# A change to a kernel

A Trainium2 kernel in Tile. Each change is traced through the code before it is run; then its result is given, and at the end why.

## The reference

~~~python
import numpy as np
def setup_inputs():
    B, S, D = (16, 2048, 1024)
    return {'x': np.random.randn(B, S, D).astype(np.float32), 'w': np.random.randn(D, D).astype(np.float32), 'decay': (0.9 * np.random.rand(D) + 0.05).astype(np.float32)}
def reference(x, w, decay):
    B, S, D = x.shape
    xw = x @ w
    out = np.zeros_like(xw)
    out[:, 0, :] = xw[:, 0, :].copy()
    for t in range(1, S):
        out[:, t, :] = decay[None, :] * out[:, t - 1, :] + xw[:, t, :]
    return out.astype(np.float32)
import numpy as _np_drawn
_drawn = setup_inputs
def setup_inputs():
    _np_drawn.random.seed(47498954)
    return _drawn()
~~~

## The kernel

This version passes the check below.

~~~python
import dataclasses
from contextlib import ExitStack
import concourse.bass as bass
import concourse.tile as tile
from concourse import mybir
from concourse._compat import with_exitstack
from concourse.masks import make_identity
FP32 = mybir.dt.float32
BF16 = mybir.dt.bfloat16
ALU = mybir.AluOpType
def _ap(ap_obj: bass.AP, new_ap, extra_offset=0):
    return dataclasses.replace(
        ap_obj,
        ap=[list(p) for p in new_ap],
        offset=ap_obj.offset + extra_offset,
    )
@with_exitstack
def kernel_body(
    ctx: ExitStack,
    tc: tile.TileContext,
    x: bass.AP,
    w: bass.AP,
    decay: bass.AP,
    out: bass.AP,
):
    nc = tc.nc
    pin = tc.keep_in_program_order
    B, S, D = x.shape
    assert w.shape == (D, D)
    NQ = 4
    P = 32
    CQ = D // NQ
    K = CQ // P
    M = K // 2
    TL = 512
    NJ = TL // P
    NC = S // TL
    R = K // 2
    CH = D // 2
    CR = CH // NQ
    const = ctx.enter_context(tc.tile_pool(name="const", bufs=1))
    sb = ctx.enter_context(tc.tile_pool(name="sb", bufs=1))
    psp = ctx.enter_context(tc.tile_pool(name="psp", bufs=1, space=bass.MemoryType.PSUM))
    turns = {}
    def ring(pool, name, count, shape, dtype=FP32):
        i = turns[name] = turns.get(name, -1) + 1
        return pool.tile(shape, dtype, name=f"{name}{i % count}")
    def quad(q):
        return slice(q * P, (q + 1) * P)
    chunks = [(b, c * TL) for b in range(B) for c in range(NC)]
    nch = len(chunks)
    groups = [[c, c + 1] for c in range(0, nch, 2)]
    for g in groups:
        assert chunks[g[0]][0] == chunks[g[1]][0]
    dec = const.tile([128, K], FP32, name="dec")
    squares = [const.tile([128, K], FP32, name="squares")]
    wsb = const.tile([128, K, K, NQ, P], BF16, name="wsb")
    wcols = wsb.rearrange("p k (h r) q i -> p k h q r i", h=2)
    def ot_tile(nj):
        return ring(sb, "ot", 4, [128, nj, CR])
    xb_of = {}
    xw_of = {}
    xt_of = {}
    def load(c, q, j0=0, j1=NJ):
        b, t0 = chunks[c]
        if c not in xb_of:
            xb_of[c] = ring(sb, "xb", 3, [128, NJ, CQ], BF16)
        pin(nc.gpsimd.dma_start(
            out=xb_of[c][quad(q), j0:j1],
            in_=_ap(x, [[D, P], [P * D, j1 - j0], [1, CQ]],
                    (b * S + t0 + j0 * P) * D + q * CQ)))
    def turn(c, j0=0, j1=NJ, m0=0, m1=M):
        if c not in xw_of:
            xw_of[c] = ring(sb, "xw", 2, [128, M, NJ, P, 2], BF16)
        src = xb_of[c][:, j0:j1].rearrange("p j c -> p (j c)").bitcast(FP32)
        dst = xw_of[c].rearrange("p m j i e -> p (m j i e)").bitcast(FP32)
        pin(nc.vector.transpose(
            out=dst.rearrange("p (m j i) -> p j m i", m=M, i=P)[:, j0:j1, m0:m1],
            in_=src.rearrange("p (j m c) -> p j m c", m=M, c=P)[:, :, m0:m1]))
    def part(c, copy, m0, m1, j0=0, j1=NJ):
        if c not in xt_of:
            xt_of[c] = ring(sb, "xt", 5, [128, M, 2, TL], BF16)
        src = xw_of[c][:, m0:m1, j0:j1].rearrange("p m j i e -> p m e (j i)")
        pin(copy(out=xt_of[c][:, m0:m1, :, j0 * P:j1 * P], in_=src))
    def matmul(ps, n, k, xt, t0=0, t1=TL, start=0, pairs=None):
        if pairs is None:
            rhs = xt[:, k // 2, k % 2, t0:t1]
        else:
            rhs = pairs[:, k // 2, t0 // P:t1 // P, :, k % 2].rearrange("p j i -> p (j i)")
        lhs = wsb[:, k, n].rearrange("p q i -> p (q i)")
        return pin(nc.tensor.matmul(
            out=ps[:, t0 % ps.shape[1]:][:, 0:t1 - t0],
            lhsT=lhs,
            rhs=rhs,
            start=(k == 0 and t0 == start),
            stop=(k == K - 1),
        ))
    last = {}
    class Tile:
        def __init__(self, g, n, ps, outlets):
            self.b, self.t0 = chunks[g[0]]
            self.T = TL * len(g)
            self.n, self.ps, self.outlets = n, ps, outlets
            self.paired = n % R != R - 1
            if len(tiles) in flips or len(tiles) - len(slots) in flips:
                self.paired = not self.paired
            self.turn = len(tiles)
            self.lot = sum(t.paired for t in tiles)
            self.prev = None if self.t0 == 0 else last[n]
            if self.t0 + self.T < S:
                last[n] = const.tile([128, 1], FP32, name=f"keep{n}", bufs=2)
                self.keep = last[n]
            else:
                self.keep = None
        @property
        def so(self):
            if not hasattr(self, "held"):
                self.held = sb.tile([128, 2 * TL + 2], FP32, name=f"so{self.turn % 4}")
            return self.held
        def decayed(self, *srcs):
            h = ring(sb, "h", 4, [128, TL])[:, 0:self.T // 2]
            size = self.T // 2 // len(srcs)
            for i, src in enumerate(srcs):
                pin(nc.scalar.activation(
                    out=h[:, i * size:(i + 1) * size], in_=src,
                    func=mybir.ActivationFunctionType.Copy,
                    scale=dec[:, self.n:self.n + 1]))
            return h
        def parts(self):
            return self.ps if isinstance(self.ps, tuple) else (self.ps,)
        def pair(self):
            if self.paired:
                self.copy()
                self.odd()
                self.zero()
                self.join()
        def copy(self):
            self.xs = sb.tile([128, 2 * TL], FP32, name=f"xs{self.lot % 3}")[:, 0:self.T]
            size = self.T // len(self.parts())
            for i, ps in enumerate(self.parts()):
                pin(nc.scalar.copy(out=self.xs[:, i * size:(i + 1) * size], in_=ps))
        def odd(self):
            size = self.T // len(self.parts())
            self.g = self.decayed(*[ps[:, 0:size:2] for ps in self.parts()])
        def zero(self):
            if self.prev is None:
                pin(nc.gpsimd.memset(self.so[:, 1:2], 0.0))
            else:
                pin(nc.scalar.copy(out=self.so[:, 1:2], in_=self.prev))
        def join(self):
            odds = self.xs[:, 1:self.T:2]
            pin(nc.gpsimd.tensor_tensor(out=odds, in0=self.g, in1=odds, op=ALU.add))
        def scan(self):
            T, n, so = self.T, self.n, self.so
            if self.paired:
                pin(nc.vector.tensor_tensor_scan(
                    out=so[:, 3:T + 2:2],
                    data0=squares[-1][:, n:n + 1].to_broadcast([128, T // 2]),
                    data1=self.xs[:, 1:T:2],
                    initial=0.0 if self.prev is None else self.prev,
                    op0=ALU.mult,
                    op1=ALU.add,
                ))
            else:
                size = T // len(self.parts())
                for i, ps in enumerate(self.parts()):
                    self.run(ps, i * size, size)
        def run(self, ps, t, size):
            n, so = self.n, self.so
            if t:
                before = so[:, t + 1:t + 2]
            else:
                before = 0.0 if self.prev is None else self.prev
            return pin(nc.vector.tensor_tensor_scan(
                out=so[:, t + 2:t + 2 + size],
                data0=dec[:, n:n + 1].to_broadcast([128, size]),
                data1=ps,
                initial=before,
                op0=ALU.mult,
                op1=ALU.add,
            ))
        def scan_half(self, half):
            size = self.T // 2
            self.run(self.ps[half], half * size, size)
        def complete(self):
            if self.paired:
                self.even()
                self.fill()
            if self.keep is not None:
                self.save()
        def even(self):
            self.h = self.decayed(self.so[:, 1:self.T + 1:2])
        def late(self, half):
            size = self.T // 2
            t = half * size
            h = ring(sb, "h", 4, [128, TL])[:, 0:size // 2]
            pin(nc.scalar.activation(
                out=h, in_=self.so[:, t + 1:t + size + 1:2],
                func=mybir.ActivationFunctionType.Copy,
                scale=dec[:, self.n:self.n + 1]))
            pin(nc.gpsimd.tensor_tensor(
                out=self.so[:, t + 2:t + size + 2:2], in0=h,
                in1=self.xs[:, t:t + size:2], op=ALU.add))
        def fill(self):
            T = self.T
            pin(nc.gpsimd.tensor_tensor(
                out=self.so[:, 2:T + 2:2], in0=self.h, in1=self.xs[:, 0:T:2], op=ALU.add))
        def save(self):
            pin(nc.scalar.copy(out=self.keep, in_=self.so[:, self.T + 1:self.T + 2]))
        def back(self, half=None):
            n, c0 = self.n, self.n % R * P
            for outlet in self.outlets:
                if half not in (None, outlet.half):
                    continue
                t0, nj = outlet.t0, outlet.nj
                pin(nc.vector.transpose(
                    out=outlet.ot[:, :, c0:c0 + P],
                    in_=self.so[:, 2 + t0:2 + t0 + nj * P].rearrange(
                        "p (i t) -> p i t", t=P)))
                outlet.missing.remove(n)
                if not outlet.missing:
                    outlet.store(self.b, self.t0)
    class Outlet:
        def __init__(self, ns, nj, half=0, queues=(nc.sync,), pieces=1):
            self.pieces = pieces
            self.ns, self.missing, self.half = ns, set(ns), half
            self.nj, self.t0, self.queues = nj, half * nj * P, queues
            self.ot = ot_tile(nj)
        def store(self, b, t0):
            n0 = self.ns[0]
            c0 = n0 % R * P
            size = len(self.ns) * P
            nj = self.nj // self.pieces
            for j in range(0, self.nj, nj):
                for i, q in enumerate((0, 2, 1, 3)):
                    pin(self.queues[i % len(self.queues)].dma_start(
                        out=_ap(out, [[D, P], [P * D, nj], [1, size]],
                                (b * S + t0 + self.t0 + j * P) * D
                                + n0 // R * CH + q * CR + c0),
                        in_=self.ot[quad(q), j:j + nj, c0:c0 + size]))
    room = [ot_tile(2 * NJ).rearrange("p j c -> p (j c)") for _ in range(2)]
    size = M * CH
    stage = {(0, 0): room[0][:, 0:size],
             (0, 1): room[0][:, size:size * 3 // 2].bitcast(BF16),
             (1, 0): room[1][:, 0:size // 2].bitcast(BF16),
             (1, 1): room[1][:, size // 2:size].bitcast(BF16)}
    def load_w(queues, h, e):
        for i, q in enumerate((0, 2, 1, 3)):
            pin(queues[i % len(queues)].dma_start(
                out=stage[h, e][quad(q)].rearrange("p (m d) -> p m d", m=M),
                in_=_ap(w, [[2 * D, P], [2 * P * D, M], [1, CH]],
                        (q * CQ + e) * D + h * CH)))
    def settle(h, e, m, copy, r0=0, r1=R):
        src = stage[h, e][:, m * CH:(m + 1) * CH]
        pin(copy(out=wcols[:, 2 * m + e, h][:, :, r0:r1],
                 in_=src.rearrange("p (q r i) -> p q r i", q=NQ, r=R)[:, :, r0:r1]))
    wide = const.tile([128, TL], FP32, name="wide")
    idle = wide[:, 0:TL // 2].bitcast(BF16)
    spare = ring(psp, "spare", 1, [128, TL])
    rows = const.tile([128, 2, P], FP32, name="rows")
    seed = const.tile([128, 128], FP32, name="seed")
    load_w((nc.sync, nc.scalar), 0, 0)
    pin(nc.vector.memset(wide, 0.0))
    pin(nc.vector.memset(seed, 0.0))
    pin(nc.scalar.copy(out=seed[:, 0:1], in_=wide[:, 0:1]))
    gate = const.tile([128, 128], BF16, name="gate")
    pin(nc.vector.memset(gate, 0.0))
    def spin(count, by, on):
        for _ in range(count):
            pin(nc.tensor.matmul(out=spare, lhsT=by, rhs=on, start=True, stop=True))
    spin(5, seed, wide)
    H = NJ // 2
    cuts = (((0, H + 2), (H + 2, NJ)), ((0, H), (H, NJ)))
    cols = const.tile([128, 2, P], FP32, name="cols")
    def load_half(i):
        for q in range(NQ):
            load(i // 2, q, *cuts[i // 2][i % 2])
    def spin_on(q):
        pin(nc.scalar.copy(out=gate[quad(q), 0:1], in_=xb_of[0][quad(q), 0, 0:1]))
        spin(1, gate, idle)
    def load_part(i):
        load_w((nc.gpsimd,), *((0, 1), (1, 0), (1, 1))[i])
    def part_one(i, copy):
        part(i // 8, copy, i % 4, i % 4 + 1, *cuts[i // 8][i // 4 % 2])
    def settle_one(i, copy, *heads):
        settle(i // 8, i // 4 % 2, i % 4, copy, *heads)
    def await_settled(i):
        mark = const.tile([128, 1], BF16, name=f"mark{i}")
        h, e, m = i // 8, i // 4 % 2, i % 4
        pin(nc.gpsimd.tensor_copy(out=mark, in_=wsb[:, 2 * m + e, h * R, 0, 0:1]))
    def load_decays(i):
        pin(nc.vector.memset(rows, 0.0))
        for q in range(NQ):
            pin(nc.sync.dma_start(
                out=rows[q * P:q * P + R],
                in_=_ap(decay, [[P, R], [CH, 2], [1, P]], q * CR)))
    def decays(i):
        pin(nc.vector.transpose(out=cols, in_=rows))
        pin(nc.vector.tensor_copy(
            out=dec.rearrange("p (h r) -> p h r", h=2), in_=cols[:, :, 0:R]))
        square(0)
    def square(i):
        pin(nc.vector.tensor_tensor(
            out=squares[-1][:, 0:K], in0=dec, in1=dec, op=ALU.mult))
    def square_again(i):
        squares.append(ring(psp, "spare1", 1, [128, TL]))
        pin(nc.scalar.copy(out=squares[1][:, 0:K], in_=squares[0]))
    ident = const.tile([128, 128], FP32, name="ident")
    def identity(i):
        pin(nc.gpsimd.memset(ident, 0.0))
        pin(nc.gpsimd.affine_select(
            out=ident, in_=ident, compare_op=ALU.not_equal, fill=1.0, base=0,
            pattern=[[-1, 128]], channel_multiplier=1))
    finals = ()
    shared = []
    def bank(name, count):
        return ring(psp, name, count, [128, R, 128])
    def cross(rs, some, where):
        for i in some:
            for r in rs:
                t = 2 + i * 128
                pin(nc.tensor.transpose(
                    out=where[i][:, r], in_=tiles[len(slots) - R + r].so[:, t:t + 128], identity=ident))
    def finale():
        late, both = ring(psp, "ps", 3, [128, TL]), ring(psp, "ps", 3, [128, 2 * TL])
        seven, end = ring(psp, "spare", 1, [128, TL]), ring(psp, "ps", 3, [128, TL])
        shared.append(both[:, 0:TL].rearrange("p (r t) -> p r t", r=R))
        return ((both[:, 0:TL // 2], late[:, TL // 2:TL]),
                (seven[:, 0:TL // 2], (both[:, TL:TL * 5 // 4], end[:, 0:TL // 4])))
    def half_of(n, half, ks=range(K)):
        ps = finals[n % R - 2][half]
        t = half * (TL // 2)
        for k in ks:
            matmul(ps, n, k, xt_of[nch - 1], t, t + TL // 2, t)
    def piece(t0, t1, ks):
        return [matmul(finals[1][1][t0 * 4 // TL - 2], K - 1, k, xt_of[nch - 1], t0, t1, t0)
                for k in ks]
    def scan_piece(t0, t1):
        return tiles[-1].run(finals[1][1][t0 * 4 // TL - 2], t0, t1 - t0)
    def ending(i):
        b, t0 = chunks[-1]
        wides = [ring(sb, *spot, [128, NQ, R, P])
                 for spot in (("xb", 3), ("xb", 3), ("xb", 3), ("h", 4))]
        def take(i, copy, src, r0=0, r1=R):
            return pin(copy(out=wides[i].rearrange("p q r i -> p r q i")[:, r0:r1],
                     in_=src[i][:, r0:r1].rearrange("p r (q i) -> p r q i", q=NQ)))
        def leave(i):
            pin(nc.sync.dma_start(
                out=_ap(out, [[D, 128], [1, CH]], (b * S + t0 + i * 128) * D + CH),
                in_=wides[i].rearrange("p q r i -> p (q r i)")))
        act, dve = nc.scalar.copy, nc.vector.tensor_copy
        top = R - 1
        low = {0: bank("spare1", 1)}
        end = TL * 3 // 4
        def apart(these, those):
            for one in these:
                for other in those:
                    tc.declare_no_dep(one.ins, other.ins, reason="they stand in different banks or columns")
        cross((1, 2, 0), (0,), low)
        piece(TL // 2, end, range(0, 2))
        take(0, act, low, 0, top)
        high = {0: bank("spare", 1)}
        cross((top,), (0,), high)
        take(0, act, high, top)
        leave(0)
        low[1] = shared[0]
        cross((1, 2, 0, top), (1,), low)
        copy = take(1, act, low)
        leave(1)
        apart(piece(TL // 2, end, range(2, K)), [copy])
        apart([scan_piece(TL // 2, end)], [copy])
        piece(end, TL, range(K))
        scan_piece(end, TL)
        low.update({2: bank("ps", 3), 3: bank("spare1", 1)})
        high.update({2: bank("spare", 1), 3: bank("ps", 3)})
        cross((1, 2, 0), (2,), low)
        cross((top,), (2,), high)
        cross((1, 2, 0), (3,), low)
        cross((top,), (3,), high)
        for i in (2, 3):
            one = take(i, act, low, 0, top)
            other = take(i, dve, high, top)
            apart([other], [one])
            leave(i)
    slots = [(g, n) for g in groups[:-1] for n in range(K)]
    slots += [([c], n) for c in groups[-1] for n in range(K)]
    tiles = []
    def turn_and_load(c):
        turn(c)
        if 2 <= c < nch - 3:
            loads.extend((c + 3, q) for q in range(NQ))
    loads = [(c, q) for c in (2, 3, 4) for q in range(NQ)]
    deeds = {
        "P": lambda s: tiles[s % len(slots)].pair(),
        "S": lambda s: tiles[s % len(slots)].scan(),
        "C": lambda s: tiles[s % len(slots)].complete(),
        "B": lambda s: tiles[s % len(slots)].back(),
        "T": turn_and_load,
        "X": lambda c: part(c, nc.scalar.copy, 0, 2),
        "Y": lambda c: part(c, nc.scalar.copy, 2, M),
        "x": lambda c: part(c, nc.vector.tensor_copy, 0, 2),
        "y": lambda c: part(c, nc.vector.tensor_copy, 2, M),
        "W": lambda i: settle_one(i, nc.vector.tensor_copy),
        "w": lambda i: settle_one(i, nc.scalar.copy),
        "M": load_half,
        "U": load_part,
        "Q": lambda i: settle_one(i, nc.vector.tensor_copy, 0, R // 2),
        "q": lambda i: settle_one(i, nc.scalar.copy, R // 2, R),
        "r": await_settled,
        "E": lambda i: turn(i // 8, *cuts[i // 8][i // 4 % 2], i % 4, i % 4 + 1),
        "F": lambda i: part_one(i, nc.vector.tensor_copy),
        "G": lambda i: part_one(i, nc.scalar.copy),
        "K": spin_on,
        "R": load_decays,
        "D": decays,
        "d": square_again,
        "I": identity,
        "V": ending,
        "l": lambda s: tiles[s % len(slots)].late(0),
        "m": lambda s: tiles[s % len(slots)].late(1),
        "p": lambda s: tiles[s % len(slots)].copy(),
        "g": lambda s: tiles[s % len(slots)].odd(),
        "z": lambda s: tiles[s % len(slots)].zero(),
        "j": lambda s: tiles[s % len(slots)].join(),
        "a": lambda s: tiles[s % len(slots)].scan_half(0),
        "b": lambda s: tiles[s % len(slots)].scan_half(1),
        "h": lambda s: tiles[s % len(slots)].even(),
        "c": lambda s: tiles[s % len(slots)].fill(),
        "k": lambda s: tiles[s % len(slots)].save(),
        "A": lambda s: tiles[s % len(slots)].back(0),
        "Z": lambda s: tiles[s % len(slots)].back(1),
        "L": lambda i: load(*loads.pop(0)) if loads else None,
    }
    agenda = {
        -99: "M0 U0 M1 M2 M3 U1 U2 w0 W1 w2 W3 K3 E0 E1 G0 E2 G1 E3 F2 G3 Q4 q4 W5 W6 W7 E4 E5 G4 E6 G5 E7 F6 G7 R E8 E9 G8 E10 G9 E11 F10 G11 E12 L E13 G12 L E14 G13 E15 L F14 G15 D",
        0: "",
        1: "",
        2: "",
        3: "W8 S1 p0 L g0 w9 z0 W12 W13 r8 w10 w11 p2 W14 L W15 L r15 z2 g2 L j0 j2",
        4: "",
        5: "S3 d L S0 p4 h0 k3 L c0 S2 g4 B3 L",
        6: "T2 B1 k0 p5 L g5 j4 B0 T3 h2 L k1 X2 L c2 k2 Y2 j5 S4 z5",
        7: "L p6 g6 L z4 L S7",
        8: "",
        9: "B2 X3 j6 h4 Y3 c4 S5 z6 h5 p8 c5 L g8 k4 k7 L S6 h6",
        10: "k5 T4",
        11: "L p9 c6 g9 B4 T5 p10 z8 j8 g10 B5",
        12: "L S8 Y4 B7 h8 j9 S9 L z9 L c8 S11 L k6 h9 p12",
        13: "g12 B8 L c9 L",
        14: "j12 B9 X4 j10 S12 z12",
        15: "X5 S13 L B11 p14 L h12 B6 L Y5 g14",
        16: "z10 c12 S10 T6 h10 c10 j14 B10 S14 p16 p15 z14 g15 g16 h14 j15 c14 B12",
        17: "S15 B13 Y6 j16 L z15 S16",
        18: "z17 T7 h15 B14 c15 z18 p17 B15 g17",
        19: "z16 p18 g18 j18 Y7 L",
        20: "h16 j17 c16 L S18 h18 X6 L p20 k18 g20 S19 k16 c18 S17",
        21: "h17 B16",
        22: "T8 X7 c17 j20 k17 z20 B17 L S20 p21 L",
        23: "g21 B18 k20 p22 B19 z21 h20 k19 g22 j21 j22 S21 S23",
        24: "",
        25: "S22 c20 L z22 h21 c21 Y8 p24",
        26: "g24 h22 T9 L",
        27: "B20 p25 B21 c22 B23 z24 p26 L g26 k22 j24 g25 k23 j25 B22 j26 k21 S24 X8 S25 z26 S26 h24 z25 h25 S27",
        28: "Y9 c24 B24 c25 B27 h26 c26",
        29: "L p28 X9 L p29 g28 B26 j28",
        30: "T10 S28 g29 X10 p30 B25 L",
        31: "S31 B31 L",
        32: "z28 z29 L h28 j29 g30 L j30 L L c28 S30 S29 B28",
        33: "h29 L",
        34: "p32 g32 c29 z30",
        35: "p33 j32 h30 B29 c30 S32 g33 j33 L L z32 Y10 p34 g34 T11 h32 X11 j34 L z33 B30 S33 h33 c32",
        36: "z34 L S35 L k32 p36 S34 c33 h34 T12",
        37: "k34",
        38: "k35 g36 L B35 k33 p37 g37 j36 B32 c34 L Y11 j37 S36 B33 L",
        39: "S37",
        40: "T13 z36 p38 z37 B34 L Y12 g38 S39 k36 L L j38 h36 X12 c36 h37 c37 B36 Y13 p40 z38 S38 B37",
        41: "g40 p41 k39 B39 T14 z40 g41",
        42: "",
        43: "j40 k38",
        44: "h38 c38 p42 k37 S40 L g42 z41 j41 j42 X13 S41 L S43",
        45: "L B38 h40 c40 X14 S42 B40 z42 L",
        46: "L h41 c41 p44 g44 h42 B41 p45 z44 j44 S44 g45 L h44 c42 p46 g46 B42 z45 z46 B43 j45 S45",
        47: "h45 Y14 j46 S46",
        48: "c44 h46 p48 S47 c45 c46 g48 B44 B45 B47 j48 B46 z48",
        -20: "z-20",
        -19: "p-20 g-20",
        -18: "j-20 S-19 S-20 k-19 B-19",
        -17: "h-20 k-20 c-20 S-18 k-18",
        -16: "I S-17 B-20 p-16 g-16 j-16",
        -15: "z-15 k-17 B-18 z-16",
        -14: "p-15 g-15 B-17 z-14 j-15",
        -13: "p-14 S-16 g-14 j-14 S-15 h-16 k-16 c-16",
        -12: "S-13 h-15 k-15 c-15 S-14 k-13",
        -11: "p-12 B-13 h-14 B-15 g-12 c-14 k-14 B-16",
        -10: "j-12 B-14 z-12 S-12 z-10 S-11",
        -9: "p-10 k-12 g-10 h-12 B-11 j-10 k-11",
        -8: "S-9 c-12 S-10 k-9",
        -7: "z-7 B-12 h-10 k-10 B-9 c-10 S-8",
        -6: "p-7 g-7 B-10 j-7 B-8",
        -5: "S-7 S-6 h-7 c-7",
        -4: "z-4 S-5 A-7",
        -3: "p-4 A-6 g-4 A-5 Z-7 Z-6 Z-5 j-4",
        -2: "a-3 S-4 l-4 m-4 a-2",
        -1: "a-1 b-3 b-2 V",
    }
    flips = (1, 13, 15, -19, -18, -11, -8, -6, -3, -2)
    later = {}
    begun = {"T": 12, "X": 11, "Y": 11}
    for c in range(5, nch):
        first = c // 2 * K
        ahead = (7, 6, 4) if c % 2 else (11, 10, 8)
        for letter, a in zip("TXY", ahead):
            if c >= begun[letter]:
                later.setdefault(first - a, []).append(f"{letter}{c}")
    def usual(s):
        paired = [t.paired for t in tiles]
        do = [f"P{s}"] if paired[s] else []
        if paired[s - 1]:
            do.append(f"S{s - 1}")
        if not paired[s]:
            do.append(f"S{s}")
        do.append(f"C{s - 1}")
        if paired[s - 2]:
            do.append(f"B{s - 2}")
        if not paired[s - 1]:
            do.append(f"B{s - 1}")
        return do + later.get(s, []) + ["L"] * (2 if len(loads) > NQ else 1)
    def rest(s):
        do = [f"S{s - 1}"] if tiles[s - 1].paired else []
        do.append(f"C{s - 1}")
        if tiles[s - 2].paired:
            do.append(f"B{s - 2}")
        return do + [f"B{s - 1}"] + later.get(s, []) + ["L"] * len(loads)
    def perform(do):
        for deed in do:
            deeds[deed[0]](int(deed[1:] or 0))
    perform(agenda[-99].split())
    spares = [spare] + [ring(psp, "spare1", 1, [128, TL])]
    for step, (g, n) in enumerate(slots):
        T = TL * len(g)
        left = step - len(slots)
        if n % R == 0:
            ns, nj = range(n, n + R), T // P
            if left == -2 * R:
                outlets = [Outlet(ns, H, half) for half in range(2)]
            else:
                pieces = 1 if left < -7 * R else nj // NJ
                outlets = [Outlet(ns, nj, pieces=pieces)]
        if left == -R:
            outlets = []
        if step == 0:
            heads = [ring(psp, "ps", 3, [128, T]) for _ in range(3)]
            firsts = [ps[:, 0:TL] for ps in heads] + [spares[0]]
            seconds = [ps[:, TL:T] for ps in heads] + [spares[1]]
            for j0, j1 in cuts[0]:
                for e in range(2):
                    for k in range(e, K, 2):
                        for i in range(R):
                            matmul(firsts[i], i, k, xt_of[0], j0 * P, j1 * P, j0 * P,
                                   pairs=None if e else xw_of[0])
            Q = cuts[1][0][1] * P
            for k0 in range(0, K, 2):
                for i in range(R):
                    for k in (k0, k0 + 1):
                        matmul(seconds[i], i, k, xt_of[1], 0, Q,
                               pairs=xw_of[1] if k0 < 4 else None)
            for i in range(R):
                for k in range(K):
                    matmul(seconds[i], i, k, xt_of[1], Q, TL, Q,
                           pairs=xw_of[1] if i < 2 else None)
        if step < R:
            ps = heads[n] if n < 3 else tuple(spares)
        else:
            if step == K + 1:
                ps = nexts
            elif step == R + 1:
                ps = fives
            elif left >= -2:
                finals = finals if left == -1 else finale()
                ps = finals[left + 2]
            elif len(g) == 2 or n % R < 3:
                ps = ring(psp, "ps", 3, [128, T])
            else:
                ps = ring(psp, "spare", 1, [128, TL])
            if step == K + 2:
                for k in range(K):
                    matmul(nexts[1], n - 1, k, xt_of[g[1]], pairs=None if k < M else xw_of[g[1]])
            todo = [(k, l) for k in range(K) for l in range(len(g))]
            if step == R:
                todo = []
                fives = ring(psp, "ps", 3, [128, T])
                for e in range(2):
                    for i, one in enumerate((ps, fives)):
                        for k in range(e, K, 2):
                            for l in range(len(g)):
                                matmul(one[:, l * TL:(l + 1) * TL], n + i, k, xt_of[g[l]])
            elif step == R + 1:
                todo = []
            elif step < K:
                todo.sort(key=lambda kl: kl[0] % 2)
            elif step == K:
                todo = []
                nexts = (ring(psp, "spare", 1, [128, TL]), ring(psp, "ps", 3, [128, T])[:, TL:T])
                for k0 in (0, M):
                    for i, one in enumerate((ps[:, 0:TL], nexts[0])):
                        for k in range(k0, k0 + M):
                            matmul(one, n + i, k, xt_of[g[0]])
                for k in range(K):
                    matmul(ps[:, TL:2 * TL], n, k, None, pairs=xw_of[g[1]])
            elif step == K + 1:
                todo = []
            if left == -2:
                for m, half in ((n, 0), (n + 1, 0), (n, 1)):
                    half_of(m, half)
            if left >= -2:
                todo = []
            if 40 <= step < 180:
                pin(nc.tensor.nop(hint="room", nofuse=True))
            for k, l in todo:
                matmul(ps[:, l * TL:(l + 1) * TL], n, k, xt_of[g[l]])
        if left == -3:
            ps = (ps[:, 0:TL // 2], ps[:, TL // 2:TL])
        tiles.append(Tile(g, n, ps, outlets))
        do = agenda.get(step, agenda.get(left) if left >= -20 else None)
        if do is None:
            do = usual(step)
        else:
            do = do.split()
            if left == -20:
                do = rest(step) + do
        perform(do)
    assert not loads
_INS = ['x', 'w', 'decay']
_OUTS = [((16, 2048, 1024), 'float32')]
def kernel(**inputs):
    import numpy as _np
    import concourse.bacc as _bacc
    import concourse.tile as _tile
    from concourse import mybir as _mybir
    from concourse.bass_utils import run_bass_kernel_spmd as _run
    nc = _bacc.Bacc("TRN2", target_bir_lowering=False, num_devices=1)
    arrays, args = {}, []
    for name in _INS:
        a = _np.ascontiguousarray(inputs[name])
        if a.dtype.kind in "iu":
            a = a.astype(_np.int64)
        arrays[f"in_{name}_dram"] = a
        args.append(nc.dram_tensor(f"in_{name}_dram", a.shape, _mybir.dt.from_np(a.dtype), kind="ExternalInput").ap())
    for i, (shape, dtype) in enumerate(_OUTS):
        dt = _mybir.dt.from_np(_np.dtype(dtype))
        args.append(nc.dram_tensor(f"out_{i}_dram", shape, dt, kind="ExternalOutput").ap())
    with _tile.TileContext(nc) as tc:
        kernel_body(tc, *args)
    r = _run(nc, [arrays], core_ids=[0])
    got = tuple(r.results[0][f"out_{i}_dram"] for i in range(len(_OUTS)))
    return got[0]
~~~

## The check

Each version is built for the chip and then run in the instruction-level simulator with its race detector on. The run must end, and the outputs must be finite and agree with the reference within bounds. A version can fail by a data race, a semaphore race, a deadlock, NaN or inf, wrong values, a read of memory that it has not written, or a refusal by the build. The simulator fills memory that was never written with NaN and refuses most reads of bytes that still belong to an earlier tile. Tile gives a tile its slot at its first write; tiles of one tag take their slots in the order in which the code first writes them, while other ready work may be reordered; a deadlock over slots is found when the kernel is built.

## Change 1, to the kernel above

~~~diff
--- before.py
+++ after.py
@@ -38,6 +38,8 @@
     R = K // 2
     CH = D // 2
     CR = CH // NQ
+    IH = 4
+    IL = P // IH
     const = ctx.enter_context(tc.tile_pool(name="const", bufs=1))
     sb = ctx.enter_context(tc.tile_pool(name="sb", bufs=1))
     psp = ctx.enter_context(tc.tile_pool(name="psp", bufs=1, space=bass.MemoryType.PSUM))
@@ -75,8 +77,9 @@
         src = xb_of[c][:, j0:j1].rearrange("p j c -> p (j c)").bitcast(FP32)
         dst = xw_of[c].rearrange("p m j i e -> p (m j i e)").bitcast(FP32)
         pin(nc.vector.transpose(
-            out=dst.rearrange("p (m j i) -> p j m i", m=M, i=P)[:, j0:j1, m0:m1],
-            in_=src.rearrange("p (j m c) -> p j m c", m=M, c=P)[:, :, m0:m1]))
+            out=dst.rearrange("p (m j a c) -> p m (j a) c", m=M, j=NJ, c=IL)[
+                :, m0:m1, j0 * IH:j1 * IH],
+            in_=src.rearrange("p (j a m c) -> p m (j a) c", a=IH, m=M, c=IL)[:, m0:m1]))
     def part(c, copy, m0, m1, j0=0, j1=NJ):
         if c not in xt_of:
             xt_of[c] = ring(sb, "xt", 5, [128, M, 2, TL], BF16)
@@ -240,18 +243,22 @@
                         in_=self.ot[quad(q), j:j + nj, c0:c0 + size]))
     room = [ot_tile(2 * NJ).rearrange("p j c -> p (j c)") for _ in range(2)]
     size = M * CH
-    stage = {(0, 0): room[0][:, 0:size],
-             (0, 1): room[0][:, size:size * 3 // 2].bitcast(BF16),
+    early = room[0][:, 0:size // 2]
+    stage = {(0, 1): room[0][:, size:size * 3 // 2].bitcast(BF16),
              (1, 0): room[1][:, 0:size // 2].bitcast(BF16),
              (1, 1): room[1][:, size // 2:size].bitcast(BF16)}
-    def load_w(queues, h, e):
-        for i, q in enumerate((0, 2, 1, 3)):
-            pin(queues[i % len(queues)].dma_start(
-                out=stage[h, e][quad(q)].rearrange("p (m d) -> p m d", m=M),
-                in_=_ap(w, [[2 * D, P], [2 * P * D, M], [1, CH]],
-                        (q * CQ + e) * D + h * CH)))
+    stage[0, 0] = room[0][:, 0:size].bitcast(BF16)[:, size:2 * size]
+    def spot(h, e, m, count=1):
+        place = early if (h, e) == (0, 0) and m < 2 else stage[h, e]
+        return place[:, m * CH:(m + count) * CH]
+    def load_w(queue, h, e, m, count=1):
+        for i in range(m, m + count):
+            pin(queue.dma_start(
+                out=spot(h, e, i),
+                in_=_ap(w, [[2 * M * IL * D, NQ * IH], [2 * D, IL], [1, CH]],
+                        (2 * IL * i + e) * D + h * CH)))
     def settle(h, e, m, copy, r0=0, r1=R):
-        src = stage[h, e][:, m * CH:(m + 1) * CH]
+        src = spot(h, e, m)
         pin(copy(out=wcols[:, 2 * m + e, h][:, :, r0:r1],
                  in_=src.rearrange("p (q r i) -> p q r i", q=NQ, r=R)[:, :, r0:r1]))
     wide = const.tile([128, TL], FP32, name="wide")
@@ -259,7 +266,8 @@
     spare = ring(psp, "spare", 1, [128, TL])
     rows = const.tile([128, 2, P], FP32, name="rows")
     seed = const.tile([128, 128], FP32, name="seed")
-    load_w((nc.sync, nc.scalar), 0, 0)
+    load_w(nc.sync, 0, 0, 0)
+    load_w(nc.scalar, 0, 0, 1)
     pin(nc.vector.memset(wide, 0.0))
     pin(nc.vector.memset(seed, 0.0))
     pin(nc.scalar.copy(out=seed[:, 0:1], in_=wide[:, 0:1]))
@@ -270,18 +278,24 @@
             pin(nc.tensor.matmul(out=spare, lhsT=by, rhs=on, start=True, stop=True))
     spin(5, seed, wide)
     H = NJ // 2
-    cuts = (((0, H + 2), (H + 2, NJ)), ((0, H), (H, NJ)))
+    cuts = (((0, 12), (12, NJ)), ((0, 5), (5, 10), (10, NJ)))
+    lots = [(c, *cut) for c in range(2) for cut in cuts[c]]
     cols = const.tile([128, 2, P], FP32, name="cols")
     def load_half(i):
         for q in range(NQ):
-            load(i // 2, q, *cuts[i // 2][i % 2])
+            load(lots[i][0], q, *lots[i][1:])
     def spin_on(q):
         pin(nc.scalar.copy(out=gate[quad(q), 0:1], in_=xb_of[0][quad(q), 0, 0:1]))
         spin(1, gate, idle)
     def load_part(i):
-        load_w((nc.gpsimd,), *((0, 1), (1, 0), (1, 1))[i])
+        h, e, m, count = i // 8, i // 4 % 2, i % 4, 2 if i < 4 else 4
+        load_w(nc.gpsimd, h, e, m, count)
+    def turn_one(i):
+        c, j0, j1 = lots[i // 4]
+        turn(c, j0, j1, i % 4, i % 4 + 1)
     def part_one(i, copy):
-        part(i // 8, copy, i % 4, i % 4 + 1, *cuts[i // 8][i // 4 % 2])
+        c, j0, j1 = lots[i // 4]
+        part(c, copy, i % 4, i % 4 + 1, j0, j1)
     def settle_one(i, copy, *heads):
         settle(i // 8, i // 4 % 2, i % 4, copy, *heads)
     def await_settled(i):
@@ -407,7 +421,7 @@
         "Q": lambda i: settle_one(i, nc.vector.tensor_copy, 0, R // 2),
         "q": lambda i: settle_one(i, nc.scalar.copy, R // 2, R),
         "r": await_settled,
-        "E": lambda i: turn(i // 8, *cuts[i // 8][i // 4 % 2], i % 4, i % 4 + 1),
+        "E": turn_one,
         "F": lambda i: part_one(i, nc.vector.tensor_copy),
         "G": lambda i: part_one(i, nc.scalar.copy),
         "K": spin_on,
@@ -432,7 +446,7 @@
         "L": lambda i: load(*loads.pop(0)) if loads else None,
     }
     agenda = {
-        -99: "M0 U0 M1 M2 M3 U1 U2 w0 W1 w2 W3 K3 E0 E1 G0 E2 G1 E3 F2 G3 Q4 q4 W5 W6 W7 E4 E5 G4 E6 G5 E7 F6 G7 R E8 E9 G8 E10 G9 E11 F10 G11 E12 L E13 G12 L E14 G13 E15 L F14 G15 D",
+        -99: "M0 U2 U4 M1 M2 M3 M4 U8 U12 w0 W1 K3 E0 E1 E2 w2 w3 E3 G0 F2 G1 W4 W5 F3 W6 W7 E4 G4 E5 E6 G5 E7 F6 G7 R E8 E9 E10 G10 E11 F11 E12 E13 E14 G14 E15 F15 L E16 G16 E17 L F17 E18 G18 E19 L F19 D",
         0: "",
         1: "",
         2: "",
@@ -558,12 +572,13 @@
                         for i in range(R):
                             matmul(firsts[i], i, k, xt_of[0], j0 * P, j1 * P, j0 * P,
                                    pairs=None if e else xw_of[0])
-            Q = cuts[1][0][1] * P
-            for k0 in range(0, K, 2):
-                for i in range(R):
-                    for k in (k0, k0 + 1):
-                        matmul(seconds[i], i, k, xt_of[1], 0, Q,
-                               pairs=xw_of[1] if k0 < 4 else None)
+            for j0, j1 in cuts[1][:2]:
+                for k0 in range(0, K, 2):
+                    for i in range(R):
+                        for k in (k0, k0 + 1):
+                            matmul(seconds[i], i, k, xt_of[1], j0 * P, j1 * P, j0 * P,
+                                   pairs=xw_of[1] if k0 < 4 else None)
+            Q = cuts[1][2][0] * P
             for i in range(R):
                 for k in range(K):
                     matmul(seconds[i], i, k, xt_of[1], Q, TL, Q,
~~~

### Trace

1. The diff, hunk by hunk.
 - Constants `IH = 4`, `IL = 8` (P = 32).
 - `turn`: new views of `xb` (source) and `xw` (destination). The 32 pairs of a block are now four runs of eight.
 - `stage`/`spot`/`load_w`: (0,0) is split into fp32 `early` and a bf16 half, and each w DMA spans 128 partitions.
 - `load_w` preamble: m 0 goes on sync and m 1 on scalar.
 - `cuts`/`lots`: chunk 0 is cut 12+4, chunk 1 is cut 5+5+6. `load_half`, `turn_one` and `part_one` index by lots.
 - Deed `E` becomes `turn_one`.
 - Agenda -99 is a new list.
 - Step 0: the `seconds` matmuls run over two cuts and then a third.

2. Does the new `turn` still agree with the new w rows? The source is `"p (j a m c) -> p m (j a) c"`, so block (j, m) holds pair 32a + 8m + c at position 8a + c. After the transpose, partition q*32 + 8a + c holds channel 256q + 64a + 16m + 2c + e. The w AP is `[[2 * M * IL * D, NQ * IH], [2 * D, IL], [1, CH]]` at offset `(2 * IL * i + e) * D`. Partition (4q+a)*8 + c therefore gets row 64(4q+a) + 2c + 16i + e, which is the same number. The contraction order matches.

3. Is the merge `(j a)` legal in both views? In the source, j steps 128 and a steps 32 with four values, so the merged step is 32. In the destination, j steps 32 and a steps 8, so the merged step is 8. For E0 both sides are [128, 1, 48, 8], and for full `turn(2)` they are [128, 4, 64, 8]. The patterns have the same number of free dims as before. The innermost run falls from 32 to 8; the Trainium skill does not say whether the 32×32 transpose needs a run of 32. This is a possible refusal, not a shown one.

4. w staging bytes. `size` is 2048 fp32. `early` covers fp32 0..1024, with m 0 in 0..512 and m 1 in 512..1024. `stage[0, 0]` is bf16 2048..4096, and m 2..3 use bf16 3072..4096, which is fp32 1536..2048. The (0,1) stage starts at fp32 2048. Nothing overlaps. The casting loads U2, U4, U8 and U12 run on `nc.gpsimd`, the only path that casts during DMA; the sync and scalar loads write fp32. U2 loads m 2 and 3 of (0,0), and the others load four m each. Every settled piece has a loader.

5. The w DMA has out [128, 512] and in_ [16, 8, 512]. The element counts agree at 65,536, and the DRAM side iterates in partition order. Whether the builder wants equal shapes is not printed.

6. Lots: 0 = (0,0,12), 1 = (0,12,16), 2 = (1,0,5), 3 = (1,5,10), 4 = (1,10,16). M0 to M4 load all of them. The turns listed are E0–E3, E4–E7, E8–E11, E12–E15 and E16–E19, so `xw_of[0]` and `xw_of[1]` are written whole. The list has three `L`, as the old one had, so the load queue is unchanged.

7. PSUM flags at step 0. `seconds[i]` gets start at k = 0 of t0 = 0, then of t0 = 160, then of t0 = 320. Each start clears the bank's written bits, but the preceding column group of that bank has already been issued through k = 7, so no open sum is lost. Columns are disjoint and TensorE completes matmuls in order.

8. Which pieces of `xt` are written? `part` copies `xw` to `xt` for one m and one j range. The F and G deeds in the new list are G0 F2 G1 F3 (lot 0, m 0, 2, 1, 3), G4 G5 F6 G7 (lot 1, all m), G10 F11 (lot 2, m 2 and 3), G14 F15 (lot 3, m 2 and 3) and G16 F17 G18 F19 (lot 4, all m). The old list had G8, G9, G12 and G13 as well. So `xt_of[1][:, 0:2, :, 0:320]` is missing, unless a later deed fills it.

9. Does step 0 read it? For the first two cuts of chunk 1, `pairs=xw_of[1] if k0 < 4 else None` takes k 0..3 (m 0, 1) from `xw` and k 4..7 from `xt` m 2, 3. For the third cut, i 2 and 3 read `xt` columns 320..512, all written by G16–F19. Chunk 0 reads odd k from `xt`, all written. Step 0 is covered.

10. Do later steps read it? At step 4 (`step == R`) the loop issues `matmul(one[:, l * TL:(l + 1) * TL], n + i, k, xt_of[g[l]])` with no `pairs`. With l = 1 and g = [0, 1] this is `xt_of[1]`; for k = 0 the moving operand is `xt[:, 0, 0, 0:512]`. Columns 0..320 of that row are in the missing set, and k = 1, 2, 3 likewise. Steps 6 and 7 use `todo` with the same `xt_of[g[l]]`, again without pairs.

11. Could another deed write them before step 4? The agenda entries for steps 0, 1 and 2 are empty; step 3 has W, S, p, L, g, w, z, r and j only. X and Y start at X2 and Y2 in step 6, and `later` starts at chunk 5. No `X1`, `Y1`, `x1` or `y1` exists. The tag `xt1` has one slot in a pool with `bufs=1`, and chunk 1 is its first tile, so no older write of that tag stands there. The bytes were never written.

12. Rest: `H` still serves `Outlet`, `cuts[1][2][0]` is 10 so Q = 320, `K3` reads `xb_of[0]` rows loaded by M0, and `await_settled` is untouched.

13. Ranking. The read at step 4 is certain on every schedule: 1280 elements per partition of `xt_of[1]` (m 0 and 1, e 0 and 1, 320 columns) feed the matmuls of n = 4 to 7 unwritten. The simulator holds NaN there, so the NaN would also travel onward, but the unwritten read comes first. The shape of the w DMA and the run of 8 in the transpose could be refused earlier by the build, yet no printed line shows it. The forecast is a read of memory that was never written.

Verdict before the run: it reads memory that it has not written, or goes out of bounds (chance of passing: 4 in 100).

### Result

The version read memory that it had not written, or went out of bounds.

~~~text
RuntimeError: Attempt to read data for sbuf tensor xt1_160 (id: 22) accessed memory that's partially uninitialized
~~~

## Trying a fix

Steps 8 and 10 found it: `xt1_160` is likely `xt_of[1]`, partially uninitialized at m 0 and 1, columns 0 to 320. A repair can supply `G8 G9 G12 G13`. Appending them to list -99 keeps the new cuts and leaves the earlier copies in their order.

~~~diff
--- before.py
+++ after.py
@@ -447,5 +447,5 @@
     }
     agenda = {
-        -99: "M0 U2 U4 M1 M2 M3 M4 U8 U12 w0 W1 K3 E0 E1 E2 w2 w3 E3 G0 F2 G1 W4 W5 F3 W6 W7 E4 G4 E5 E6 G5 E7 F6 G7 R E8 E9 E10 G10 E11 F11 E12 E13 E14 G14 E15 F15 L E16 G16 E17 L F17 E18 G18 E19 L F19 D",
+        -99: "M0 U2 U4 M1 M2 M3 M4 U8 U12 w0 W1 K3 E0 E1 E2 w2 w3 E3 G0 F2 G1 W4 W5 F3 W6 W7 E4 G4 E5 E6 G5 E7 F6 G7 R E8 E9 E10 G10 E11 F11 E12 E13 E14 G14 E15 F15 L E16 G16 E17 L F17 E18 G18 E19 L F19 G8 G9 G12 G13 D",
         0: "",
         1: "",
~~~

Lots 2 and 3 of m 0 and 1 are columns 0 to 160 and 160 to 320, so four copies fill `xt_of[1]` before step 4. Their sources come from E8, E9, E12 and E13, earlier in the list, and `T3` overwrites that `xw` slot only at step 6. No tile is added. The remaining risk is a wrong value that the stopped run could not show; the row order of w and x agrees, so a pass is likely. Chance of passing: 91 in 100.

The patched version passed the check.

The run confirms that no later unwritten read, race or wrong value was hidden behind the first; the patched version was not run on a chip. The patch cures the fault: the missing bytes are now written. The four added copies write only `xt_of[1]`, and with them the refused read is gone, so `xt1_160` was the tile of chunk 1. The patch keeps the rest of the change and takes back only the omission of these four ScalarE copies, now placed after `F19`. The empty entries of steps 0 to 2 could hold them too, since `xw_of[1]` stands until step 6; no run tested that.

## Why change 1 failed

Deciding rule, from the code and the check's terms: each column that a matmul reads from `xt` needs an earlier `part` write. In the earlier passing kernel the same step 4 matmuls were protected by `G8`, `G9`, `G12` and `G13`.

A chip would also be harmed: by the code, leftover SBUF bytes would be multiplied into column groups n 4 to 7 of chunk 1. Not run.

The trace in hindsight. Steps 8 to 11 decided it; the 1280 elements and columns 0 to 320 hold.

Step 11's "`later` starts at chunk 5" is loose: the loop starts there, but `begun = {"T": 12, "X": 11, "Y": 11}` lets in nothing before chunk 11. Its conclusion stands.

The doubts left open in steps 3 and 5, the transpose's inner run of 8 and the w DMA's [128, 512] against [16, 8, 512], rested on rules not printed. The patched version keeps both lines, so build and simulator accept them; the chip is not run.

To carry over. When a change re-cuts how a buffer is filled in pieces, list each piece's writer against every later reader of the whole buffer, including readers that lack the bypass (`pairs` here) which hides the gap in the first use.
